# Hybrid decoder step with latent attention, memory attention and product-key experts

A Trainium2 kernel in raw Bass, and a series of changes to it. Each change is traced through the code, then its result is given.

The kernel runs one step for 512 prompt rows and 32 sample rows, with every SBUF buffer a fixed byte range of one `arena` tensor and all matmul results in eight PSUM banks called `bank`. SP issues most loads apart from those in `gather`, PE does matmuls and transposes, ACT does exponentials and most copies out of PSUM, and DVE does maxima, normalisation, residual sums and top-16 picking. Each engine has its own program, and only named semaphores order them: a producer's last instruction raises a count, and a consumer waits for the number that belongs to its trip. Attention is a software pipeline over 48 units in `ATT` that rotates over three score banks, two transpose banks and small rings such as `prb` and `prbT`. Later phases reuse the bytes of earlier ones, so the same waits also protect buffers that share addresses.

## The inputs

The reference program's inputs, by name, type and shape:

~~~text
x_prompt: float32 [1, 512, 1024]
x_sample: float32 [8, 4, 1024]
cache_kv_latent: float32 [1, 160, 128, 256]
cache_k_rope: float32 [1, 160, 128, 32]
state_pool: float32 [1, 8, 15, 512]
cache_mem_k: float32 [1, 8, 256, 4, 128]
cache_mem_v: float32 [1, 8, 256, 4, 128]
page_table: int32 [8, 16]
mem_prompt: float32 [1, 256, 1024]
attn_norm: float32 [1, 1024]
w_in: float32 [1, 1024, 4768]
q_norm: float32 [1, 384]
kv_norm: float32 [1, 256]
w_q_up: float32 [1, 384, 8, 96]
w_uk: float32 [1, 256, 8, 64]
w_uv: float32 [1, 256, 8, 64]
w_pool_grp: float32 [1, 4, 128, 128]
pool_scale: float32 [1, 512]
mem_norm: float32 [1, 1024]
w_mem_k: float32 [1, 1024, 4, 128]
w_mem_v: float32 [1, 1024, 4, 128]
w_pool_out: float32 [1, 512, 1024]
w_mla_out: float32 [1, 512, 1024]
w_x_out: float32 [1, 512, 1024]
w_o: float32 [1, 1024, 1024]
ffn_norm: float32 [1, 1024]
w_peer_q: float32 [1, 1024, 8, 256]
peer_k1: float32 [1, 128, 128]
peer_k2: float32 [1, 128, 128]
peer_u: float32 [1, 16384, 1024]
peer_v: float32 [1, 16384, 1024]
final_norm: float32 [1024]
~~~

## The kernel

This version passes the check below. Parts that the changes do not touch are left out, as marked.

~~~python
from contextlib import ExitStack
import concourse.bass as bass
from concourse import mybir
from concourse.bass import DynSlice, IndirectOffsetOnAxis
ALU = mybir.AluOpType
ACT = mybir.ActivationFunctionType
F32 = mybir.dt.float32
U32 = mybir.dt.uint32
AX_X = mybir.AxisListType.X
P = 128
D = 1024
DK = D // P
EPS = 1e-6
NS = 32
NB = 8
TS = 4
SEQ = 512
NT = NS + SEQ
HALF = NT // 2
TILES = 1 + SEQ // P
MEM = 256
HIST = 15
PG = 4
H = 8
NOPE, ROPE, VD = 64, 32, 64
QD = NOPE + ROPE
QL, KL = 384, 256
XH, XD = 4, 128
PAGES, PAGE = 16, 128
PGRP = 4
LATW = KL + ROPE
OFF_U, OFF_CQ, OFF_CKV, OFF_KR, OFF_QX, OFF_G = 0, 512, 896, 1152, 1184, 1696
EH, NKEY, TOPK = 8, 128, 16
ITS = 17
RING = 8
VCRED = 16 - RING
Q_LOADS = [0, 1, 2, 3] + list(range(16))
EARLY = 4
Q_STEPS = 6
PICK_ROW = 10
NEG = -3.0e38
MLA_SCALE = float(QD) ** -0.5
MEM_SCALE = float(XD) ** -0.5
def rows(t):
    return NS if t == 0 else P
def cols(t):
    return slice(0, NS) if t == 0 else slice(NS + (t - 1) * P, NS + t * P)
def slot(t):
    return (t - 1) % TILES
STREAM = [("qkv", 0, 256), ("qkv", 256, 256), ("qkv", 512, 160),
          ("u", 0, 256), ("u", 256, 256), ("qx", 0, 256), ("qx", 256, 256),
          ("mk", 0, 256), ("mk", 256, 256), ("mv", 0, 256), ("mv", 256, 256)]
WRING = 4
# ... lines 54 to 65 left out
UNITS = list(stream_units())
LAST_QKV = max(n for n, u in enumerate(UNITS) if u[1] == "qkv")
LAST_U = max(n for n, u in enumerate(UNITS) if u[1] == "u")
ATT = [("mla", q, h, P * (q + 1)) for q in range(4) for h in range(H)]
ATT += [("mem", q, h, MEM) for q in range(4) for h in range(XH)]
def att_groups():
    out = []
    for n, (kind, q, h, _) in enumerate(ATT):
        if h == 0:
            out.append([kind, q, n, n])
        out[-1][3] = n
    return out
GROUPS = att_groups()
GROUP_OF = {n: g for g, (_, _, a, b) in enumerate(GROUPS) for n in range(a, b + 1)}
def hybrid_step(nc, x_prompt, x_sample, cache_lat, cache_kr, state_pool, cache_mk, cache_mv, page_table,
# ... lines 81 to 84 left out
    with ExitStack() as ctx:
        sem = lambda name: ctx.enter_context(nc.semaphore(name))
        ARENA = 207 * 1024
        arena = ctx.enter_context(nc.sbuf_tensor("arena", [P, ARENA // 4], F32))
        bank = ctx.enter_context(nc.psum_tensor("bank", [P, 8, 512], F32))
        def at(kb, shape, dt=F32):
            n = 1
            for s in shape:
                n *= s
            a = int(kb * 256)
            assert a == kb * 256 and a + n <= ARENA // 4, (kb, shape)
            v = arena[:, a:a + n]
            if dt != F32:
                v = v.bitcast(dt)
            if len(shape) > 1:
                names = "abcd"[:len(shape)]
                v = v.rearrange(f"p ({' '.join(names)}) -> p {' '.join(names)}",
                                **{n: s for n, s in zip(names, shape)})
            return v
# ... lines 104 to 139 left out
        wring = at(115.75, [WRING, DK, 256])
        mnT = at(147.75, [DK, MEM])
        wqup = at(155.75, [3, 768])
        xin = at(164.75, [3, D])
# ... lines 144 to 161 left out
        qrot = at(163, [NB, H, TS])
        latT = at(164, [2, 2, 512])
        krpT = at(172, [2, 512])
        scor = at(176, [2080])
        prob = at(184.25, [2080])
        probT = at(60, [17, NS])
        olat = at(203.5, [KL])
        olatT = at(62.5 - 8.5, [2, H, NB, TS])
        osmp = at(58, [512])
        smem = at(115.75, [4, 2, 2, 512])
        smT = at(147.75, [XH, MEM])
        sms = at(151.75, [XH, MEM])
        smpT = at(155.75, [XH, 2, TS])
        smo = at(156, [512])
        kT = at(142, [H, SEQ])
        vtm = at(158, [4, 512])
        mkT = at(166, [XH, MEM])
        prb = at(170, [3, 512])
        prbT = at(176, [2, 4, P])
        otm = at(180, [2, 512])
        wmg = at(62.5, [2, 3, 12, P])
        mgT = at(98.5, [DK, NT])
        sig = at(115.5, [2, 2, HALF])
# ... lines 185 to 236 left out
        uk_mm, uk_ev, ql_mm, ql_ev = map(sem, ("uk_mm", "uk_ev", "ql_mm", "ql_ev"))
        ld_page = [sem(f"ld_page{i}") for i in range(8)]
        pt_mm, pt_ev, pt_ed, ps_mm, ps_ev, ps_max, ps_exp, pp_mm, pp_ev, pv_free, pv_mm, pv_ev, po_mm, po_ev = map(
            sem, ("pt_mm", "pt_ev", "pt_ed", "ps_mm", "ps_ev", "ps_max", "ps_exp", "pp_mm", "pp_ev", "pv_free",
                  "pv_mm", "pv_ev", "po_mm", "po_ev"))
        so_mm, so_ev, sot_mm, sot_ev = map(sem, ("so_mm", "so_ev", "sot_mm", "sot_ev"))
        ld_sm0 = 16 * PGRP * NB // 2
        (mt_mm, mt_ev, ms_mm, ms_max, ms_exp, mp_mm, mp_ev, mo_mm, mo_ev, mx_mm, mx_ev) = map(
            sem, ("mt_mm", "mt_ev", "ms_mm", "ms_max", "ms_exp", "mp_mm", "mp_ev", "mo_mm", "mo_ev",
# ... lines 246 to 270 left out
        def _(sp):
            n_store = 0
            def store(dst, src):
                nonlocal n_store
                n_store += 1
                sp.dma_start(dst, src).then_inc(stored, 16)
            def load_x(i):
                if i >= 3:
# ... lines 279 to 287 left out
            def load_stream(j):
# ... lines 289 to 292 left out
                if what in ("qkv", "u", "qx"):
                    c += {"qkv": OFF_CQ, "u": OFF_U, "qx": OFF_QX}[what]
                    src = w_in[0][:, c:c + w]
                else:
                    src = (w_mem_k if what == "mk" else w_mem_v)[0].rearrange("d h e -> d (h e)")[:, c:c + w]
                sp.dma_start(wring[:, j % WRING, :, 0:w], src.rearrange("(k p) n -> p k n", p=P)).then_inc(
                    ld_ring[j % WRING], 16)
            sp.dma_start(ident[:], c_ident.rearrange("a p n -> p a n")).then_inc(ld_const, 16)
# ... lines 301 to 324 left out
            sp.dma_start(wuv[:], w_uv[0].rearrange("(k p) h e -> p k (h e)", p=P)).then_inc(ld_w, 16)
            for j in range(4, len(STREAM)):
                load_stream(j)
            sp.wait_ge(st_ev, len(UNITS))
            for k, dst in enumerate((mk_p, mv_p)):
                store(dst[0, 0].rearrange("(m p) h e -> p m (h e)", p=P), mkv[:, k])
            sp.wait_ge(q_norm_done, 10)
            sp.wait_ge(kr_done, 1)
            for dst, src in ((lat_s[0].rearrange("b t c -> (b t) c"), cqkv[0:NS, 0, QL:QL + KL]),
                             (lat_p[0, 0].rearrange("(t p) c -> p t c", p=P), cqkv[:, 1:, QL:QL + KL]),
                             (kr_s[0].rearrange("b t c -> (b t) c"), krp[0:NS, 0, NOPE:QD]),
                             (kr_p[0, 0].rearrange("(t p) c -> p t c", p=P), krp[:, 1:, NOPE:QD])):
                sp.dma_start(dst, src).then_inc(st_lat, 16)
            sp.wait_ge(qu_mm, 2 * TILES)
            sp.dma_start(wpool[:], w_pool_grp[0].rearrange("g c d -> c g d")).then_inc(ld_pool, 16)
# ... lines 340 to 345 left out
            def load_group(b, g):
                s = (b % 2) * 4 + g
                if b >= 2:
                    sp.wait_ge(pv_free, 4 * (b - 2) + g + 1)
                for k in range(PGRP):
                    n = b * PAGES + g * PGRP + k
                    page = sp.value_load(pagetab[0:1, n:n + 1], min_val=0, max_val=cache_lat.shape[1] - 1)
                    sp.dma_start(pages[:, s, k, 0:KL],
                                 cache_lat[0][DynSlice(page, 1)].rearrange("a p c -> (a p) c")).then_inc(ld_page[s], 16)
            sp.wait_ge(ld_gain, 16 * 10)
            for b in range(NB):
                for g in range(4):
                    load_group(b, g)
            sp.wait_ge(pv_mm, NB)
            for b in range(NB):
                if b >= 4:
                    sp.wait_ge(mo_mm, b - 3)
                    sp.wait_ge(mt_mm, 2 * (b - 3))
                for k, src in enumerate((cache_mk, cache_mv)):
                    sp.dma_start(smem[:, b % 4, k], src[0, b].rearrange("(m p) h e -> p m (h e)", p=P)).then_inc(
                        ld_page[b % 4], 16)
            def load_merge(f):
                if f >= 2:
                    sp.wait_ge(mg_mm, 3 * (f - 1))
                for i, wout in enumerate((w_pool_out, w_mla_out, w_x_out)):
                    c = OFF_G + i * D + f * P
                    sp.dma_start(wmg[:, f % 2, i, 0:8], w_in[0][:, c:c + P].rearrange("(k p) n -> p k n", p=P)).then_inc(
                        ld_mg[f % 2], 16)
                    sp.dma_start(wmg[:, f % 2, i, 8:12],
                                 wout[0][:, f * P:(f + 1) * P].rearrange("(k p) n -> p k n", p=P)).then_inc(
                        ld_mg[f % 2], 16)
            sp.wait_ge(at_mm, len(ATT))
            sp.wait_ge(at_pv, len(ATT))
            sp.wait_ge(at_xm, len(GROUPS))
            sp.wait_ge(st_lat, 16 * 4)
            load_merge(0)
# ... lines 382 to 431 left out
            def gather(ring, land, k, table, ix):
                pool.sem_inc(carrier, 1)
                pool.indirect_dma_start(out=ring[:, k % RING], out_offset=None, in_=table[0],
                                        in_offset=IndirectOffsetOnAxis(ap=ix, axis=0)).then_inc(land[k % RING], 16)
# ... lines 436 to 462 left out
        def _(pe):
            def turn(dst, src, n):
                return pe.transpose(dst, src, eye[0:n, 0:n])
            def sum_k(dst, lhs, rhs, n):
                for k in range(n):
                    last = pe.matmul(dst, lhs(k), rhs(k), start=(k == 0), stop=(k == n - 1))
                return last
# ... lines 470 to 508 left out
            def turn_c(t):
# ... lines 510 to 519 left out
                for k in range(2):
                    turn(bank[:, b + 1, k * P:k * P + r], cqkv[0:r, t, QL + k * P:QL + (k + 1) * P], r)
                turn(bank[0:QD, b + 1, 2 * P:2 * P + r], krp[0:r, t], r).then_inc(c_mm, 1)
            rest = list(range(LAST_U + 1, len(UNITS)))
            for t in range(TILES):
# ... lines 525 to 528 left out
            pe.wait_ge(ld_w, 48)
            pe.wait_ge(st_ev, len(UNITS))
            pe.wait_ge(c_ev_d, TILES)
            pe.wait_ge(c_ev_a, TILES)
# ... lines 533 to 586 left out
            def page_turns(b, g):
                n = 4 * b + g
                pe.wait_ge(ld_page[n % 8], 16 * PGRP * (b // 2 + 1))
                pe.wait_ge(u_in[n % 8], 16 * PGRP * (b // 2 + 1))
                if n >= 1:
# ... lines 592 to 615 left out
            def page_probs(b):
# ... lines 617 to 620 left out
                for k in range(PAGES):
                    last = turn(bank[:, 5, k * NS:(k + 1) * NS], prob[0:NS, k * P:(k + 1) * P], NS)
                last.then_inc(pp_mm, 1)
                turn(bank[0:NS, 6, 0:NS], prob[0:NS, PAGES * P:PAGES * P + NS], NS).then_inc(pp_mm, 1)
            def page_values(b):
                pe.wait_ge(pp_ev, 2 * (b + 1))
# ... lines 627 to 636 left out
            def page_out(b):
                pe.wait_ge(pv_ev, b + 1)
                for c in range(2):
                    last = turn(bank[:, 6, 64 + c * NS:64 + (c + 1) * NS], olat[0:NS, c * P:(c + 1) * P], NS)
                last.then_inc(po_mm, 1)
            pe.wait_ge(ql_ev, 3)
# ... lines 643 to 667 left out
                                     wuv[:, c, h * VD:(h + 1) * VD], start=(c == 0), stop=(c == 1))
            last.then_inc(so_mm, 1)
            pe.wait_ge(so_ev, 1)
            for c in range(4):
                last = turn(bank[:, 4, c * NS:(c + 1) * NS], osmp[0:NS, c * P:(c + 1) * P], NS)
            last.then_inc(sot_mm, 1)
            pe.wait_ge(pt_ev, 4 * NB)
            pe.wait_ge(pt_ed, 8 * NB)
            def mem_turns(b):
                pe.wait_ge(ld_page[b % 4], ld_sm0 + 32 * (b // 4 + 1))
                if b >= 1:
                    pe.wait_ge(mt_ev, 2 * b)
                for i in range(2):
                    for k in range(4):
                        h, m = 2 * i + k // 2, k % 2
                        last = turn(bank[:, i, k * P:(k + 1) * P], smem[:, b % 4, 0, m, h * XD:(h + 1) * XD], P)
                    last.then_inc(mt_mm, 1)
            def mem_scores(b):
                pe.wait_ge(mt_ev, 2 * (b + 1))
                if b >= 1:
                    pe.wait_ge(ms_exp, XH * b)
                for h in range(XH):
                    last = pe.matmul(bank[0:TS, 2 + h // 2, (h % 2) * MEM:(h % 2 + 1) * MEM],
                                     qxT[:, h, b * TS:(b + 1) * TS], smT[:, h], start=True, stop=True)
                last.then_inc(ms_mm, 1)
            def mem_probs(b):
                pe.wait_ge(ms_exp, XH * (b + 1))
                if b >= 1:
                    pe.wait_ge(mp_ev, b)
                for h in range(XH):
                    for m in range(2):
                        last = turn(bank[:, 5, (h * 2 + m) * TS:(h * 2 + m + 1) * TS],
                                    sms[0:TS, h, m * P:(m + 1) * P], TS)
                last.then_inc(mp_mm, 1)
            def mem_values(b):
                pe.wait_ge(mp_ev, b + 1)
                if b >= 1:
                    pe.wait_ge(mo_ev, b)
                for h in range(XH):
                    for m in range(2):
                        last = pe.matmul(bank[0:TS, 6, h * XD:(h + 1) * XD], smpT[:, h, m],
                                         smem[:, b % 4, 1, m, h * XD:(h + 1) * XD],
                                         start=(m == 0), stop=(m == 1))
                last.then_inc(mo_mm, 1)
            def mem_out(b):
                pe.wait_ge(mo_ev, b + 1)
                if b >= 1:
                    pe.wait_ge(mx_ev, b)
                for c in range(4):
                    last = turn(bank[:, 7, c * TS:(c + 1) * TS], smo[0:TS, c * P:(c + 1) * P], TS)
                last.then_inc(mx_mm, 1)
            mem_turns(0)
# ... lines 720 to 732 left out
            for n in range(14):
# ... lines 734 to 736 left out
                if n < 2:
                    for k in range(4):
                        h, m = 2 * n + k // 2, k % 2
                        last = turn(bank[:, b, k * P:(k + 1) * P], mkv[:, 0, m, h * XD:(h + 1) * XD], P)
                elif n < 10:
                    h = n - 2
# ... lines 743 to 748 left out
            def att_scores(u):
                kind, q, h, L = ATT[u]
                if u >= 3:
                    pe.wait_ge(at_exp, u - 2)
                dst = bank[:, u % 3, 0:L]
                if kind == "mla":
                    pe.matmul(dst, qT[0:QD, h, cols(q + 1)], kT[0:QD, h, 0:L], start=True, stop=True).then_inc(at_mm, 1)
                else:
                    pe.matmul(dst, qxT[:, h, cols(q + 1)], mkT[:, h], start=True, stop=True).then_inc(at_mm, 1)
            def att_turn(u):
                L = ATT[u][3]
                pe.wait_ge(at_exp, u + 1)
                if u >= 2:
                    pe.wait_ge(at_te, u - 1)
                for k in range(L // P):
                    last = turn(bank[:, 3 + u % 2, k * P:(k + 1) * P], prb[:, u % 3, k * P:(k + 1) * P], P)
                last.then_inc(at_tm, 1)
            def att_values(u):
                kind, q, h, L = ATT[u]
                g = GROUP_OF[u]
                pe.wait_ge(at_te, u + 1)
                if h == 0 and g >= 2:
                    pe.wait_ge(at_oe, g - 1)
                if kind == "mla":
                    last = sum_k(bank[:, 5 + g % 2, h * VD:(h + 1) * VD], lambda k: prbT[:, u % 2, k],
                                 lambda k: vtm[:, k, h * VD:(h + 1) * VD], L // P)
                else:
                    last = sum_k(bank[:, 5 + g % 2, h * XD:(h + 1) * XD], lambda k: prbT[:, u % 2, k],
                                 lambda k: mkv[:, 1, k, h * XD:(h + 1) * XD], L // P)
                last.then_inc(at_pv, 1)
            def att_out(g):
                pe.wait_ge(at_oe, g + 1)
                if g >= 1:
                    pe.wait_ge(at_xe, g)
                for c in range(4):
                    last = turn(bank[:, 7, c * P:(c + 1) * P], otm[:, g % 2, c * P:(c + 1) * P], P)
                last.then_inc(at_xm, 1)
            pe.wait_ge(kv_ev, 14)
            pe.wait_ge(krk_done, 1)
            for u in range(len(ATT) + 5):
                if u < len(ATT):
                    att_scores(u)
                if 2 <= u <= len(ATT) + 1:
                    att_turn(u - 2)
                if 3 <= u <= len(ATT) + 2:
                    att_values(u - 3)
                for g, (_, _, _, end) in enumerate(GROUPS):
                    if u - 5 == end:
                        att_out(g)
            pe.wait_ge(at_xe, len(GROUPS))
            for n in range(3 * DK):
                f, i = n // 3, n % 3
                if i == 0:
                    pe.wait_ge(ld_mg[f % 2], 16 * 6 * (f // 2 + 1))
                if n >= 2:
                    pe.wait_ge(mg_ev, n - 1)
                src = (pyT, moT, xoT)[i]
                for half in range(2):
                    span = slice(half * HALF, (half + 1) * HALF)
                    sum_k(bank[:, 4 * (n % 2) + half, 0:HALF], lambda k: wmg[:, f % 2, i, k],
                          lambda k: xnT[:, k, span], DK)
                for half in range(2):
                    span = slice(half * HALF, (half + 1) * HALF)
                    last = sum_k(bank[:, 4 * (n % 2) + 2 + half, 0:HALF], lambda k: wmg[:, f % 2, i, 8 + k],
                                 lambda k: src[:, k, span], 4)
                last.then_inc(mg_mm, 1)
            pe.wait_ge(mg_ev, 3 * DK)
            pe.wait_ge(ld_wo, 48)
            def resid(i):
                t = (i + 1) % TILES
                for c in range(2):
                    n = 2 * i + c
                    if n >= 4:
                        pe.wait_ge(wo_ev, n - 3)
                    sum_k(bank[0:rows(t), n % 4], lambda k: mgT[:, k, cols(t)],
                          lambda k: wo[:, k, c * 512:(c + 1) * 512], DK).then_inc(wo_mm, 1)
            def turn_h(i):
                r = rows((i + 1) % TILES)
                pe.wait_ge(h_norm, i + 1)
                for c in range(2):
                    n = 2 * i + c
                    if n >= 4:
                        pe.wait_ge(hT_ev, n - 3)
                    for k in range(4):
                        last = turn(bank[:, 4 + n % 4, k * P:k * P + r], hn[0:r, i, (4 * c + k) * P:(4 * c + k + 1) * P], r)
                    last.then_inc(hT_mm, 1)
            resid(0)
            resid(1)
            pe.wait_ge(ld_keys, 32)
            for a in range(2):
                last = turn(bank[:, 7, a * P:(a + 1) * P], keys[:, a], P)
            last.then_inc(key_mm, 1)
            turn_h(0)
            pe.wait_ge(hT_ev, 2)
            for j in range(EARLY):
                pe.wait_ge(ld_pq[j % 2], 16 * (j // 2 + 1))
                sum_k(bank[:, 6, j * P:(j + 1) * P], lambda k: wpq[:, j % 2, k], lambda k: hnT[:, k, cols(1)],
                      DK).then_inc(pq_mm, 1)
            pe.wait_ge(key_ev, 1)
            pe.wait_ge(pq_ev, 1)
            for j in range(EARLY):
                last = pe.matmul(bank[:, 7, j * P:(j + 1) * P], qp[:, 0, j * P:(j + 1) * P], keysT[:, j % 2],
                                 start=True, stop=True)
            last.then_inc(sc_mm, 1)
            resid(2)
            pe.wait_ge(sc_ev, 1)
            turn_h(1)
            for i in range(3, TILES):
                resid(i)
                turn_h(i - 1)
            turn_h(TILES - 1)
            def queries(j):
                i = EARLY + j
                pe.wait_ge(ld_pq[i % 2], 16 * (i // 2 + 1))
# ... lines 863 to 867 left out
            def key_scores(j):
                pe.wait_ge(pq_ev, j + 2)
                pe.wait_ge(sc_ev, j + 1)
                for t in range(1, TILES):
                    pe.matmul(bank[:, 6, (t - 1) * P:t * P], qp[:, j % 2, cols(t)], keysT[:, j % 2], start=True, stop=True)
                pe.matmul(bank[0:NS, 7, 0:P], qp[:, j % 2, 0:NS], keysT[:, j % 2], start=True, stop=True).then_inc(sc_mm, 1)
# ... lines 874 to 900 left out
        def _(act):
            chain = 0
            def link(ins):
                nonlocal chain
                chain += 1
                ins.then_inc(act_chain, 1)
                act.wait_ge(act_chain, chain)
            def copy(dst, src, scale=1.0):
                return act.activation(dst, src, ACT.Copy, scale=scale)
            def root_mean(r, col, src, width):
                link(act.activation(junk[0:r, 0:width], src, ACT.Square, accum_out=ss[0:r, col:col + 1]))
                return act.activation(std[0:r, col:col + 1], ss[0:r, col:col + 1], ACT.Sqrt, scale=1.0 / width,
                                      bias=eps[0:r])
            act.wait_ge(zeroed, 5)
            def squares(i):
                act.wait_ge(ld_x[i % 3], 16 * (i // 3 + 1))
                r = NS if i == 0 else P
                root_mean(r, i, xin[0:r, i % 3], D).then_inc(sqrt_done, 1)
# ... lines 919 to 952 left out
            def out_c(t):
                r = rows(t)
                act.wait_ge(c_mm, 2 * (t + 1))
                b = 2 * (t % 2) + 1
                copy(cT[:, :, cols(t)], bank[:, b, 0:2 * P].rearrange("p (k r) -> p k r", k=2)[:, :, 0:r])
                copy(krT[NOPE:QD, cols(t)], bank[NOPE:QD, b, 2 * P:2 * P + r]).then_inc(c_ev_a, 1)
# ... lines 959 to 992 left out
            for c in range(2):
                src = bank[:, 4].rearrange("p (h c b t) -> p c b h t", h=H, c=2, b=NB)[:, c]
                copy(qlat[:, c], src).then_inc(ql_ev, 1)
            def turn_out(n):
                act.wait_ge(pt_mm, 3 * n + 1)
                if n >= 2:
                    act.wait_ge(ps_mm, 5 * ((n - 2) // 4) + (n - 2) % 4 + 1)
                copy(latT[:, n % 2, 0], bank[:, 0]).then_inc(pt_ev, 1)
            def score_out(b, g):
                m = 5 * b + g
                act.wait_ge(ps_mm, m + 1)
                w = 512 if g < 4 else NS
                copy(scor[0:NS, g * 512:g * 512 + w], bank[0:NS, 3 + m % 2, 0:w]).then_inc(ps_ev, 1)
            act.wait_ge(st_pool, 16 * (NB + 1))
            def page_exp(b):
                act.wait_ge(ps_max, b + 1)
                if b >= 1:
                    act.wait_ge(pp_mm, 2 * b)
                act.activation(prob[0:NS], scor[0:NS], ACT.Exp, scale=MLA_SCALE, bias=smx[0:NS, b:b + 1],
                               accum_out=ssum[0:NS, b:b + 1]).then_inc(ps_exp, 1)
# ... lines 1013 to 1029 left out
            def mem_keys_out(b):
                if b >= 1:
                    act.wait_ge(ms_mm, b)
                for i in range(2):
                    act.wait_ge(mt_mm, 2 * b + i + 1)
                    copy(smT[:, 2 * i:2 * i + 2].rearrange("p a b -> p (a b)"), bank[:, i]).then_inc(mt_ev, 1)
            mem_keys_out(0)
            for b in range(NB + 2):
                if b < NB:
                    act.wait_ge(ms_max, b + 1)
                    if b >= 1:
                        act.wait_ge(mp_mm, b)
                    for h in range(XH):
                        act.activation(sms[0:TS, h], bank[0:TS, 2 + h // 2, (h % 2) * MEM:(h % 2 + 1) * MEM], ACT.Exp,
                                       scale=MEM_SCALE, bias=mmx[0:TS, h:h + 1],
                                       accum_out=msum[0:TS, 4 * (b % 2) + h:4 * (b % 2) + h + 1]).then_inc(ms_exp, 1)
# ... lines 1046 to 1051 left out
            for n in range(14):
                act.wait_ge(kv_mm, n + 1)
                if n < 2:
                    dst, r = mkT[:, 2 * n:2 * n + 2].rearrange("p a b -> p (a b)"), P
                elif n < 10:
                    dst, r = kT[0:NOPE, n - 2], NOPE
                else:
                    dst, r = vtm[:, n - 10], P
                copy(dst, bank[0:r, n % 8]).then_inc(kv_ev, 1)
            for u in range(len(ATT) + 6):
                if u < len(ATT):
                    kind, q, h, L = ATT[u]
                    act.wait_ge(at_max, u + 1)
                    if u >= 3:
                        act.wait_ge(at_tm, u - 2)
                    act.activation(prb[:, u % 3, 0:L], bank[:, u % 3, 0:L], ACT.Exp,
                                   scale=MLA_SCALE if kind == "mla" else MEM_SCALE, bias=nmax[:, u:u + 1],
                                   accum_out=rsum[:, u:u + 1]).then_inc(at_exp, 1)
                if 2 <= u <= len(ATT) + 1:
                    L = ATT[u - 2][3]
                    act.wait_ge(at_tm, u - 1)
                    if u >= 4:
                        act.wait_ge(at_pv, u - 3)
                    copy(prbT[:, u % 2, 0:L // P].rearrange("p a b -> p (a b)"),
                         bank[:, 3 + u % 2, 0:L]).then_inc(at_te, 1)
                for g, (kind, q, _, end) in enumerate(GROUPS):
                    if u - 5 == end:
                        act.wait_ge(at_xm, g + 1)
                        dst = moT if kind == "mla" else xoT
                        copy(dst[:, :, cols(q + 1)], bank[:, 7].rearrange("p (c n) -> p c n", c=4)).then_inc(at_xe, 1)
            for n in range(3 * DK):
                act.wait_ge(mg_mm, n + 1)
                if n >= 2:
                    act.wait_ge(mg_ev, n - 1)
                b = 4 * (n % 2)
                act.activation(sig[:, n % 2], bank[:, b:b + 2, 0:HALF], ACT.Sigmoid).then_inc(mg_sig, 1)
            def resid_mean(i):
                t = (i + 1) % TILES
                act.wait_ge(wo_ev, 2 * (i + 1))
                if i >= 1:
                    act.wait_ge(h_norm, i)
                root_mean(rows(t), 0, hall[0:rows(t), i], D).then_inc(h_sqrt, 1)
            def turn_h_out(i):
                t = (i + 1) % TILES
                r = rows(t)
                for c in range(2):
                    n = 2 * i + c
                    act.wait_ge(hT_mm, n + 1)
                    copy(hnT[:, 4 * c:4 * c + 4, cols(t)],
                         bank[:, 4 + n % 4].rearrange("p (k r) -> p k r", k=4)[:, :, 0:r]).then_inc(hT_ev, 1)
            def query_out(j):
                act.wait_ge(pq_mm, EARLY + j + 1)
                act.wait_ge(sc_mm, max(j, 1))
                copy(qp[:, j % 2].rearrange("p (a b) -> p a b", a=2), bank[:, 4:6, 0:HALF]).then_inc(pq_ev, 1)
# ... lines 1106 to 1112 left out
            def picked_exp(n):
                act.wait_ge(tk_gap, n)
                act.activation(gexp[:], top[:], ACT.Exp).then_inc(tk_exp, 1)
# ... lines 1116 to 1122 left out
            def tile_copy(dst, it, done):
                act.sem_inc(carrier, 1)
                if isinstance(it, int):
                    src = hn[:, (it + 1) % 4 if it < ITS - 2 else slot(0)]
                else:
                    src = hn[:, DynSlice((it + 1) % 4, 1)].rearrange("p a d -> p (a d)")
                act.activation(dst, src, ACT.Copy).then_inc(done, 1)
            resid_mean(0)
            act.wait_ge(key_mm, 1)
            copy(keysT.rearrange("p a b -> p (a b)"), bank[:, 7, 0:2 * P]).then_inc(key_ev, 1)
            turn_h_out(0)
            act.wait_ge(pq_mm, EARLY)
            copy(qp[:, 0, 0:EARLY * P], bank[:, 6]).then_inc(pq_ev, 1)
            resid_mean(1)
            act.wait_ge(sc_mm, 1)
            copy(scores[:, 0].rearrange("p a b -> p (a b)"), bank[:, 7]).then_inc(sc_ev, 1)
            copy(hA[:], hn[:, 0]).then_inc(h_a, 1)
            resid_mean(2)
            turn_h_out(1)
            picked_exp(1)
            resid_mean(3)
            turn_h_out(2)
            resid_mean(4)
            turn_h_out(3)
            turn_h_out(4)
            act.wait_ge(hn_rep, 1)
            copy(hB[:], hn[:, 0]).then_inc(h_b, 1)
            query_out(0)
            query_out(1)
            scores_out(0)
            act.wait_ge(u_free, RING + 16)
            act.activation(act_g[:], act_a[:], ACT.Gelu).then_inc(gelu_done, 1)
            query_out(2)
            scores_out(1)
# ... lines 1157 to 1192 left out
        def _(dve):
            chain = 0
            def link(ins):
                nonlocal chain
                chain += 1
                ins.then_inc(dve_chain, 1)
                dve.wait_ge(dve_chain, chain)
# ... lines 1200 to 1202 left out
            def scale_x(i):
                r = NS if i == 0 else P
                dve.wait_ge(sqrt_done, i + 1)
                link(dve.reciprocal(rstd[0:r, i:i + 1], std[0:r, i:i + 1]))
                ts(xin[0:r, i % 3], xin[0:r, i % 3], rstd[0:r, i:i + 1], None, ALU.mult).then_inc(xs_done, 1)
            def out_x(i):
                r = NS if i == 0 else P
                for c in range(2):
                    n = 2 * i + c
                    dve.wait_ge(xT_mm, n + 1)
                    src = bank[:, n % 4].rearrange("p (k r) -> p k r", k=4)[:, :, 0:r]
                    g = (gattn if i < TILES else gmem)[:, 4 * c:4 * c + 4].unsqueeze(2).to_broadcast([P, 4, r])
                    dst = xnT[:, 4 * c:4 * c + 4, cols(i)] if i < TILES else \
                        mnT[:, 4 * c:4 * c + 4, (i - TILES) * P:(i - TILES + 1) * P]
                    tt(dst, src, g, ALU.mult).then_inc(xT_ev, 1)
            for i in range(8):
                if i < 7:
# ... lines 1220 to 1223 left out
            for t in range(TILES):
# ... lines 1225 to 1232 left out
                stt(cqkv[0:r, t, QL:QL + KL], cqkv[0:r, t, QL:QL + KL], rstd[0:r, 1:2], gkv[0:r], ALU.mult,
                    ALU.mult).then_inc(q_norm_done, 1)
            def rope(dst, src, cos, sin, ta, tb):
                half = ROPE // 2
                x1, x2 = src[..., 0:half], src[..., half:ROPE]
# ... lines 1238 to 1245 left out
            for t in range(TILES):
                r = rows(t)
                dve.wait_ge(c_mm, 2 * t + 1)
                src = bank[:, 2 * (t % 2), 0:3 * P].rearrange("p (k r) -> p k r", k=3)[:, :, 0:r]
                tt(qnT[:, :, cols(t)], src, gq.unsqueeze(2).to_broadcast([P, 3, r]), ALU.mult).then_inc(c_ev_d, 1)
            for t in range(TILES):
                r = rows(t)
# ... lines 1253 to 1260 left out
            dve.wait_ge(hi_ev, 1)
            dve.wait_ge(st_mm, len(UNITS))
            dve.wait_ge(qu_mm, 2 * TILES)
            for g in range(PG):
# ... lines 1265 to 1292 left out
            def largest(b):
                dve.wait_ge(ps_ev, 5 * (b + 1))
                new = scor[0:NS, PAGES * PAGE:PAGES * PAGE + NS]
                link(tt(new, new, smask[0:NS, b], ALU.add))
                link(dve.reduce_max(smx0[0:NS, b:b + 1], scor[0:NS], AX_X))
                ts(smx[0:NS, b:b + 1], smx0[0:NS, b:b + 1], -MLA_SCALE, None, ALU.mult).then_inc(ps_max, 1)
# ... lines 1299 to 1325 left out
            for b in range(NB + 1):
                if b < NB:
                    dve.wait_ge(ms_mm, b + 1)
                    link(dve.reduce_max(mmx0[0:TS], bank[0:TS, 2:4].rearrange("p a (h m) -> p (a h) m", h=2), AX_X))
                    if b >= 1:
                        dve.wait_ge(ms_exp, XH * b)
                    ts(mmx[0:TS], mmx0[0:TS], -MEM_SCALE, None, ALU.mult).then_inc(ms_max, 1)
                if b >= 1:
                    dve.wait_ge(mp_mm, b)
                    if b >= 2:
                        dve.wait_ge(mo_mm, b - 1)
                    dve.tensor_copy(smpT.rearrange("p h m t -> p (h m t)"), bank[:, 5, 0:XH * 2 * TS]).then_inc(mp_ev, 1)
                    s = 4 * ((b - 1) % 2)
                    if b >= 2:
                        dve.wait_ge(mo_ev, b - 1)
                    link(dve.reciprocal(mrec[0:TS], msum[0:TS, s:s + 4]))
                    dve.wait_ge(mo_mm, b)
                    if b >= 2:
                        dve.wait_ge(mx_mm, b - 1)
                    tt(smo[0:TS].rearrange("p (h e) -> p h e", h=XH), bank[0:TS, 6].rearrange("p (h e) -> p h e", h=XH),
                       mrec[0:TS].unsqueeze(2).to_broadcast([TS, XH, XD]), ALU.mult).then_inc(mo_ev, 1)
            dve.wait_ge(kv_mm, 2)
            dve.tensor_copy(kT[NOPE:QD], krT[NOPE:QD, NS:NT].unsqueeze(1).to_broadcast([ROPE, H, SEQ])).then_inc(krk_done, 1)
            for u in range(len(ATT) + 4):
                if u < len(ATT):
                    kind, q, h, L = ATT[u]
                    dve.wait_ge(at_mm, u + 1)
                    if kind == "mla":
                        d = bank[:, u % 3, L - P:L]
                        link(tt(d, d, causal[:], ALU.add))
                    link(dve.reduce_max(nmax0[:, u:u + 1], bank[:, u % 3, 0:L], AX_X))
                    ts(nmax[:, u:u + 1], nmax0[:, u:u + 1], -(MLA_SCALE if kind == "mla" else MEM_SCALE), None,
                       ALU.mult).then_inc(at_max, 1)
                for g, (kind, q, first, end) in enumerate(GROUPS):
                    if u - 4 == end:
                        n = end - first + 1
                        dve.wait_ge(at_exp, end + 1)
                        link(dve.reciprocal(rinv[:, first:end + 1], rsum[:, first:end + 1]))
                        dve.wait_ge(at_pv, end + 1)
                        if g >= 2:
                            dve.wait_ge(at_xm, g - 1)
                        tt(otm[:, g % 2].rearrange("p (h e) -> p h e", h=n),
                           bank[:, 5 + g % 2].rearrange("p (h e) -> p h e", h=n),
                           rinv[:, first:end + 1].unsqueeze(2).to_broadcast([P, n, 512 // n]), ALU.mult).then_inc(at_oe, 1)
            for n in range(3 * DK):
                f, i = n // 3, n % 3
# ... lines 1372 to 1384 left out
            for q in range(1, 4):
                dve.memset(hall[32 * q:32 * q + 32, slot(0)], 0.0)
            def resid(i):
                r = rows((i + 1) % TILES)
                for c in range(2):
                    n = 2 * i + c
                    dve.wait_ge(wo_mm, n + 1)
                    part = hall[0:r, i, c * 512:(c + 1) * 512]
                    tt(part, part, bank[0:r, n % 4], ALU.add).then_inc(wo_ev, 1)
                dve.wait_ge(h_sqrt, i + 1)
                link(dve.reciprocal(rstd[0:r, i:i + 1], std[0:r, 0:1]))
                stt(hn[0:r, i], hall[0:r, i], rstd[0:r, i:i + 1], gffn[0:r], ALU.mult, ALU.mult).then_inc(h_norm, 1)
            def step(ins):
                dve.drain()
# ... lines 1399 to 1404 left out
            def pick_sides(at_step):
                step(dve.tensor_copy(sc.rearrange("p a b -> p (a b)"),
                                     scores[:, DynSlice(at_step, 1)].rearrange("p x a b -> p (x a b)")))
                for q in range(4):
                    top16(val[:, q], vix[:, q], sc[:, q])
                step(dve.tensor_copy(vixf[:], vix[:]))
            def pick_pairs(n):
                for h in range(2):
                    step(tt(cand[:, h].rearrange("p (a b) -> p a b", a=16), val[:, 2 * h].unsqueeze(2).to_broadcast([P, 16, 16]),
                            val[:, 2 * h + 1].unsqueeze(1).to_broadcast([P, 16, 16]), ALU.add))
                for h in range(2):
                    top16(top0[:, h], sel[:, h], cand[:, h])
                tt(top[:], top0[:], top0[:, :, 0:1].to_broadcast([P, 2, 16]), ALU.subtract).then_inc(tk_gap, 1)
                ts(sela[:], sel[:], 4, None, ALU.logical_shift_right)
                step(ts(selb[:], sel[:], 15, None, ALU.bitwise_and))
                dve.tensor_copy(selaf[:], sela[:])
                step(dve.tensor_copy(selbf[:], selb[:]))
                for side, pos, dst in ((0, selaf, e1), (1, selbf, e2)):
                    step(tt(onehot[:], pos.rearrange("p a b -> p (a b)").unsqueeze(2).to_broadcast([P, 32, 16]),
                            iota16.unsqueeze(1).to_broadcast([P, 32, 16]), ALU.is_equal))
                    for h in range(2):
                        part = onehot[:, 16 * h:16 * h + 16]
                        last = tt(part, part, vixf[:, 2 * h + side].unsqueeze(1).to_broadcast([P, 16, 16]), ALU.mult)
                    step(last)
                    step(dve.reduce_sum(dst.rearrange("p a b -> p (a b)"), onehot[:], AX_X))
                stt(idN[:].rearrange("p (a b) -> p a b", a=2), e1[:], float(NKEY), e2[:], ALU.mult, ALU.add).then_inc(id_next, 1)
                dve.wait_ge(tk_exp, n)
                step(dve.reduce_sum(gs2[:, 0:2], gexp[:], AX_X))
                step(dve.reciprocal(gr2[:, 0:2], gs2[:, 0:2]))
                step(tt(gN.rearrange("p (a b) -> p a b", a=2), gexp[:], gr2[:, 0:2].unsqueeze(2).to_broadcast([P, 2, 16]),
                        ALU.mult))
# ... lines 1436 to 1442 left out
            def weights(n, diags, gates):
                dve.wait_ge(gelu_done, n)
                if diags is not None:
                    dve.wait_ge(diag_done, diags)
                tt(wts[:], act_g[:], gates, ALU.mult).then_inc(w_done, 1)
# ... lines 1448 to 1450 left out
                if isinstance(it, int):
                    y = hall[:, it % 4 if it < ITS - 1 else slot(0)]
                else:
                    y = hall[:, DynSlice(it % 4, 1)].rearrange("p a d -> p (a d)")
                tt(y, y, bank[:, 2 * b:2 * b + 2].rearrange("p a b -> p (a b)"), ALU.add).then_inc(acc_free, 1)
            def hand_over(n):
                dve.tensor_copy(idA[:], idN[:]).then_inc(id_a, 1)
                dve.tensor_copy(gB[:], gN[:, 16:32]).then_inc(g_b, 1)
            resid(0)
            resid(1)
            dve.wait_ge(sc_ev, 1)
            pick_sides(0)
            resid(2)
            pick_pairs(1)
            hand_over(1)
            dve.wait_ge(id_a, 1)
            dve.tensor_copy(idB[:], idA[:, 16:32]).then_inc(id_b, 1)
            resid(3)
            resid(4)
            dve.wait_ge(h_norm, TILES)
            for q in range(1, 4):
                last = dve.tensor_copy(hn[32 * q:32 * q + 32, slot(0)], hn[0:32, slot(0)])
            last.then_inc(hn_rep, 1)
            products(0, hA, h_a, 1)
            weights(1, None, gN[:, 0:16])
            def one_step(it):
                first = isinstance(it, int) and it == 0
                if first:
# ... lines 1479 to 1519 left out
_INS = ["x_prompt", "x_sample", "cache_kv_latent", "cache_k_rope", "state_pool", "cache_mem_k", "cache_mem_v",
# ... lines 1521 to 1523 left out
_OUTS = [(1, SEQ, D), (NB, TS, D), (1, 1, SEQ, KL), (1, 1, SEQ, ROPE), (1, 1, HIST, 512),
         (1, 1, MEM, XH, XD), (1, 1, MEM, XH, XD), (1, NB, TS, KL), (1, NB, TS, ROPE), (1, NB, HIST, 512)]
def shape_constants():
    import numpy as np
# ... lines 1528 to 1548 left out
def kernel(**inputs):
# ... lines 1550 to 1555 left out
    for name in _INS:
        a = _np.ascontiguousarray(inputs[name])
        arrays[f"in_{name}_dram"] = a
        args.append(nc.dram_tensor(f"in_{name}_dram", a.shape, _mybir.dt.from_np(a.dtype), kind="ExternalInput").ap())
    for name, a in shape_constants().items():
        arrays[f"in_{name}_dram"] = a
        args.append(nc.dram_tensor(f"in_{name}_dram", a.shape, _mybir.dt.from_np(a.dtype), kind="ExternalInput").ap())
    for i, shape in enumerate(_OUTS):
        args.append(nc.dram_tensor(f"out_{i}_dram", shape, F32, kind="ExternalOutput").ap())
# ... lines 1565 to 1568 left out
~~~

## The check

Each version is built for the chip and then run in the instruction-level simulator with its race detector on. The run must end, and the outputs must be finite and agree with the reference within bounds. A version can fail by a data race (a PSUM bank conflict among them), a semaphore race, a deadlock, NaN or inf, wrong values, a read of memory that it has not written, or a refusal by the build. The simulator fills memory that was never written with NaN and refuses most reads of bytes that still belong to an earlier tile.

## Change 1, to the kernel above

This one passes the check and is taken as given; a later change starts from it.

~~~diff
--- before.py
+++ after.py
@@ -358,12 +358,12 @@
                     load_group(b, g)
             sp.wait_ge(pv_mm, NB)
             for b in range(NB):
-                if b >= 4:
-                    sp.wait_ge(mo_mm, b - 3)
-                    sp.wait_ge(mt_mm, 2 * (b - 3))
+                if b >= 3:
+                    sp.wait_ge(mo_mm, b - 2)
+                    sp.wait_ge(mt_mm, 2 * (b - 2))
                 for k, src in enumerate((cache_mk, cache_mv)):
-                    sp.dma_start(smem[:, b % 4, k], src[0, b].rearrange("(m p) h e -> p m (h e)", p=P)).then_inc(
-                        ld_page[b % 4], 16)
+                    sp.dma_start(smem[:, b % 3, k], src[0, b].rearrange("(m p) h e -> p m (h e)", p=P)).then_inc(
+                        ld_page[b % 3], 16)
             def load_merge(f):
                 if f >= 2:
                     sp.wait_ge(mg_mm, 3 * (f - 1))
@@ -674,13 +674,13 @@
             pe.wait_ge(pt_ev, 4 * NB)
             pe.wait_ge(pt_ed, 8 * NB)
             def mem_turns(b):
-                pe.wait_ge(ld_page[b % 4], ld_sm0 + 32 * (b // 4 + 1))
+                pe.wait_ge(ld_page[b % 3], ld_sm0 + 32 * (b // 3 + 1))
                 if b >= 1:
                     pe.wait_ge(mt_ev, 2 * b)
                 for i in range(2):
                     for k in range(4):
                         h, m = 2 * i + k // 2, k % 2
-                        last = turn(bank[:, i, k * P:(k + 1) * P], smem[:, b % 4, 0, m, h * XD:(h + 1) * XD], P)
+                        last = turn(bank[:, i, k * P:(k + 1) * P], smem[:, b % 3, 0, m, h * XD:(h + 1) * XD], P)
                     last.then_inc(mt_mm, 1)
             def mem_scores(b):
                 pe.wait_ge(mt_ev, 2 * (b + 1))
@@ -706,7 +706,7 @@
                 for h in range(XH):
                     for m in range(2):
                         last = pe.matmul(bank[0:TS, 6, h * XD:(h + 1) * XD], smpT[:, h, m],
-                                         smem[:, b % 4, 1, m, h * XD:(h + 1) * XD],
+                                         smem[:, b % 3, 1, m, h * XD:(h + 1) * XD],
                                          start=(m == 0), stop=(m == 1))
                 last.then_inc(mo_mm, 1)
             def mem_out(b):
~~~

## Change 2, on top of change 1

~~~diff
--- before.py
+++ after.py
@@ -168,11 +168,11 @@
         olat = at(203.5, [KL])
         olatT = at(62.5 - 8.5, [2, H, NB, TS])
         osmp = at(58, [512])
-        smem = at(115.75, [4, 2, 2, 512])
-        smT = at(147.75, [XH, MEM])
-        sms = at(151.75, [XH, MEM])
-        smpT = at(155.75, [XH, 2, TS])
-        smo = at(156, [512])
+        smem = at(115.75, [3, 2, 2, 512])
+        smT = at(139.75, [XH, MEM])
+        sms = at(143.75, [XH, MEM])
+        smpT = at(147.75, [XH, 2, TS])
+        smo = at(148, [512])
         kT = at(142, [H, SEQ])
         vtm = at(158, [4, 512])
         mkT = at(166, [XH, MEM])
@@ -785,15 +785,15 @@
                 last.then_inc(at_xm, 1)
             pe.wait_ge(kv_ev, 14)
             pe.wait_ge(krk_done, 1)
-            for u in range(len(ATT) + 5):
+            for u in range(len(ATT) + 4):
                 if u < len(ATT):
                     att_scores(u)
+                if 1 <= u <= len(ATT):
+                    att_turn(u - 1)
                 if 2 <= u <= len(ATT) + 1:
-                    att_turn(u - 2)
-                if 3 <= u <= len(ATT) + 2:
-                    att_values(u - 3)
+                    att_values(u - 2)
                 for g, (_, _, _, end) in enumerate(GROUPS):
-                    if u - 5 == end:
+                    if u - 4 + 1 == end + 1:
                         att_out(g)
             pe.wait_ge(at_xe, len(GROUPS))
             for n in range(3 * DK):
@@ -1058,7 +1058,7 @@
                 else:
                     dst, r = vtm[:, n - 10], P
                 copy(dst, bank[0:r, n % 8]).then_inc(kv_ev, 1)
-            for u in range(len(ATT) + 6):
+            for u in range(len(ATT) + 5):
                 if u < len(ATT):
                     kind, q, h, L = ATT[u]
                     act.wait_ge(at_max, u + 1)
@@ -1067,15 +1067,15 @@
                     act.activation(prb[:, u % 3, 0:L], bank[:, u % 3, 0:L], ACT.Exp,
                                    scale=MLA_SCALE if kind == "mla" else MEM_SCALE, bias=nmax[:, u:u + 1],
                                    accum_out=rsum[:, u:u + 1]).then_inc(at_exp, 1)
-                if 2 <= u <= len(ATT) + 1:
-                    L = ATT[u - 2][3]
-                    act.wait_ge(at_tm, u - 1)
-                    if u >= 4:
-                        act.wait_ge(at_pv, u - 3)
-                    copy(prbT[:, u % 2, 0:L // P].rearrange("p a b -> p (a b)"),
-                         bank[:, 3 + u % 2, 0:L]).then_inc(at_te, 1)
+                if 1 <= u <= len(ATT):
+                    L = ATT[u - 1][3]
+                    act.wait_ge(at_tm, u)
+                    if u >= 3:
+                        act.wait_ge(at_pv, u - 2)
+                    copy(prbT[:, (u - 1) % 2, 0:L // P].rearrange("p a b -> p (a b)"),
+                         bank[:, 3 + (u - 1) % 2, 0:L]).then_inc(at_te, 1)
                 for g, (kind, q, _, end) in enumerate(GROUPS):
-                    if u - 5 == end:
+                    if u - 4 == end + 1:
                         act.wait_ge(at_xm, g + 1)
                         dst = moT if kind == "mla" else xoT
                         copy(dst[:, :, cols(q + 1)], bank[:, 7].rearrange("p (c n) -> p c n", c=4)).then_inc(at_xe, 1)
@@ -1346,7 +1346,7 @@
                        mrec[0:TS].unsqueeze(2).to_broadcast([TS, XH, XD]), ALU.mult).then_inc(mo_ev, 1)
             dve.wait_ge(kv_mm, 2)
             dve.tensor_copy(kT[NOPE:QD], krT[NOPE:QD, NS:NT].unsqueeze(1).to_broadcast([ROPE, H, SEQ])).then_inc(krk_done, 1)
-            for u in range(len(ATT) + 4):
+            for u in range(len(ATT) + 3):
                 if u < len(ATT):
                     kind, q, h, L = ATT[u]
                     dve.wait_ge(at_mm, u + 1)
@@ -1357,7 +1357,7 @@
                     ts(nmax[:, u:u + 1], nmax0[:, u:u + 1], -(MLA_SCALE if kind == "mla" else MEM_SCALE), None,
                        ALU.mult).then_inc(at_max, 1)
                 for g, (kind, q, first, end) in enumerate(GROUPS):
-                    if u - 4 == end:
+                    if u - 3 == end:
                         n = end - first + 1
                         dve.wait_ge(at_exp, end + 1)
                         link(dve.reciprocal(rinv[:, first:end + 1], rsum[:, first:end + 1]))
~~~

The change shrinks `smem` to three slots, moves `smT`, `sms`, `smpT` and `smo` down, and shortens the attention pipeline on PE, ACT and DVE by one iteration. Two things are to be checked: whether the moved buffers overlap only memory that is dead while they are live, `kT` included, and whether the shifted waits on `at_tm`, `at_te`, `at_pv`, `at_oe` and `at_xm` can all be met in order.

Three `smem` slots end at 139.75, and the four moved buffers fill 139.75 to 150. The printed earlier owners there, `wring` and `mnT`, serve the weight stream, which PE closes with `pe.wait_ge(st_ev, len(UNITS))`. The first moved write, in `mem_keys_out(0)`, waits for `mt_mm`, which PE raises behind that line. `kT` takes 142 to 158. DVE writes it after `kv_mm` is 2 and ACT from 3 on, and PE's `for n in range(14)` loop stands behind the memory section's reads, so the buffers are dead by then.

In iteration u, PE's `att_turn(u - 1)` and `att_values(u - 2)` need ACT through u - 1, and `att_out(g)` at end + 4 needs DVE's `at_oe` from end + 3. DVE needs PE's `att_scores(u)`, and at end + 3 the values of PE iteration end + 2. ACT needs DVE's maximum u, `at_tm` from PE iteration u, and `at_pv` and `at_xm` from u - 1. The order PE, DVE, ACT closes no circle. The last group, end 47, falls at 51, 50 and 52, inside ranges of 52, 51 and 53.

Verdict: it passes the check.

Result: the version passed the check.

## Change 3, to the kernel above

~~~diff
--- before.py
+++ after.py
@@ -833,7 +833,6 @@
                         last = turn(bank[:, 4 + n % 4, k * P:k * P + r], hn[0:r, i, (4 * c + k) * P:(4 * c + k + 1) * P], r)
                     last.then_inc(hT_mm, 1)
             resid(0)
-            resid(1)
             pe.wait_ge(ld_keys, 32)
             for a in range(2):
                 last = turn(bank[:, 7, a * P:(a + 1) * P], keys[:, a], P)
@@ -850,6 +849,7 @@
                 last = pe.matmul(bank[:, 7, j * P:(j + 1) * P], qp[:, 0, j * P:(j + 1) * P], keysT[:, j % 2],
                                  start=True, stop=True)
             last.then_inc(sc_mm, 1)
+            resid(1)
             resid(2)
             pe.wait_ge(sc_ev, 1)
             turn_h(1)
@@ -1058,7 +1058,7 @@
                 else:
                     dst, r = vtm[:, n - 10], P
                 copy(dst, bank[0:r, n % 8]).then_inc(kv_ev, 1)
-            for u in range(len(ATT) + 6):
+            for u in range(len(ATT) + 5):
                 if u < len(ATT):
                     kind, q, h, L = ATT[u]
                     act.wait_ge(at_max, u + 1)
@@ -1067,15 +1067,15 @@
                     act.activation(prb[:, u % 3, 0:L], bank[:, u % 3, 0:L], ACT.Exp,
                                    scale=MLA_SCALE if kind == "mla" else MEM_SCALE, bias=nmax[:, u:u + 1],
                                    accum_out=rsum[:, u:u + 1]).then_inc(at_exp, 1)
-                if 2 <= u <= len(ATT) + 1:
-                    L = ATT[u - 2][3]
-                    act.wait_ge(at_tm, u - 1)
-                    if u >= 4:
-                        act.wait_ge(at_pv, u - 3)
-                    copy(prbT[:, u % 2, 0:L // P].rearrange("p a b -> p (a b)"),
-                         bank[:, 3 + u % 2, 0:L]).then_inc(at_te, 1)
+                if 1 <= u <= len(ATT):
+                    L = ATT[u - 1][3]
+                    act.wait_ge(at_tm, u)
+                    if u >= 3:
+                        act.wait_ge(at_pv, u - 2)
+                    copy(prbT[:, (u - 1) % 2, 0:L // P].rearrange("p a b -> p (a b)"),
+                         bank[:, 3 + (u - 1) % 2, 0:L]).then_inc(at_te, 1)
                 for g, (kind, q, _, end) in enumerate(GROUPS):
-                    if u - 5 == end:
+                    if u - 4 == end + 1:
                         act.wait_ge(at_xm, g + 1)
                         dst = moT if kind == "mla" else xoT
                         copy(dst[:, :, cols(q + 1)], bank[:, 7].rearrange("p (c n) -> p c n", c=4)).then_inc(at_xe, 1)
@@ -1133,18 +1133,15 @@
             turn_h_out(0)
             act.wait_ge(pq_mm, EARLY)
             copy(qp[:, 0, 0:EARLY * P], bank[:, 6]).then_inc(pq_ev, 1)
-            resid_mean(1)
             act.wait_ge(sc_mm, 1)
             copy(scores[:, 0].rearrange("p a b -> p (a b)"), bank[:, 7]).then_inc(sc_ev, 1)
             copy(hA[:], hn[:, 0]).then_inc(h_a, 1)
-            resid_mean(2)
-            turn_h_out(1)
+            resid_mean(1)
             picked_exp(1)
-            resid_mean(3)
-            turn_h_out(2)
-            resid_mean(4)
-            turn_h_out(3)
-            turn_h_out(4)
+            for i in range(2, TILES):
+                resid_mean(i)
+                turn_h_out(i - 1)
+            turn_h_out(TILES - 1)
             act.wait_ge(hn_rep, 1)
             copy(hB[:], hn[:, 0]).then_inc(h_b, 1)
             query_out(0)
@@ -1457,16 +1454,15 @@
                 dve.tensor_copy(idA[:], idN[:]).then_inc(id_a, 1)
                 dve.tensor_copy(gB[:], gN[:, 16:32]).then_inc(g_b, 1)
             resid(0)
-            resid(1)
             dve.wait_ge(sc_ev, 1)
             pick_sides(0)
-            resid(2)
+            resid(1)
             pick_pairs(1)
             hand_over(1)
             dve.wait_ge(id_a, 1)
             dve.tensor_copy(idB[:], idA[:, 16:32]).then_inc(id_b, 1)
-            resid(3)
-            resid(4)
+            for i in range(2, TILES):
+                resid(i)
             dve.wait_ge(h_norm, TILES)
             for q in range(1, 4):
                 last = dve.tensor_copy(hn[32 * q:32 * q + 32, slot(0)], hn[0:32, slot(0)])
~~~

The change makes ACT copy `prbT` one attention iteration earlier and moves the `resid(1)` work on PE, ACT and DVE behind the first key scores. Two things are to be checked: whether ACT's earlier `at_tm` wait can always be met by PE's unchanged `att_turn(u - 2)` schedule, and whether the three reordered streams meet each other's `wo_ev`, `h_sqrt`, `h_norm` and `tk_gap` waits without a cycle.

In iteration u ACT copies unit u - 1 after `act.wait_ge(at_tm, u)`, and PE raises `at_tm` to u by `att_turn(u - 1)` in its iteration u + 1. On the way PE waits for `at_exp` up to u, from ACT iteration u - 1, for `at_te` up to u - 2, from ACT iteration u - 2, for `at_oe` from DVE iteration u - 1 or earlier, and for `at_xe` from ACT iteration u - 4 or earlier. None of these lies in ACT's iteration u, so the wait is met. The `at_pv` count u - 2 comes from PE iteration u and frees slot `(u - 1) % 2`.

DVE runs `resid(1)`, `pick_pairs(1)`, `resid(2)`; ACT runs `resid_mean(1)`, `picked_exp(1)`, `resid_mean(2)`. PE's `resid(1)` brings `wo_mm` to 4, DVE's adds bring `wo_ev` to 4, ACT gives `h_sqrt` 2 and DVE `h_norm` 2. `tk_gap` is then answered by `tk_exp`. PE's `resid(2)` needs `wo_ev` 2, from `resid(0)`. From there `resid(i)` on PE needs `wo_ev` from tile i - 2, and `turn_h(i - 1)` and `resid_mean(i)` need `h_norm` i. Every wait points to an earlier call.

Verdict: it passes the check.

Result: the version passed the check.

## Change 4, on top of change 2

~~~diff
--- before.py
+++ after.py
@@ -1058,7 +1058,7 @@
                 else:
                     dst, r = vtm[:, n - 10], P
                 copy(dst, bank[0:r, n % 8]).then_inc(kv_ev, 1)
-            for u in range(len(ATT) + 5):
+            for u in range(len(ATT) + 6):
                 if u < len(ATT):
                     kind, q, h, L = ATT[u]
                     act.wait_ge(at_max, u + 1)
@@ -1067,15 +1067,15 @@
                     act.activation(prb[:, u % 3, 0:L], bank[:, u % 3, 0:L], ACT.Exp,
                                    scale=MLA_SCALE if kind == "mla" else MEM_SCALE, bias=nmax[:, u:u + 1],
                                    accum_out=rsum[:, u:u + 1]).then_inc(at_exp, 1)
-                if 1 <= u <= len(ATT):
-                    L = ATT[u - 1][3]
-                    act.wait_ge(at_tm, u)
-                    if u >= 3:
-                        act.wait_ge(at_pv, u - 2)
-                    copy(prbT[:, (u - 1) % 2, 0:L // P].rearrange("p a b -> p (a b)"),
-                         bank[:, 3 + (u - 1) % 2, 0:L]).then_inc(at_te, 1)
+                if 2 <= u <= len(ATT) + 1:
+                    L = ATT[u - 2][3]
+                    act.wait_ge(at_tm, u - 1)
+                    if u >= 4:
+                        act.wait_ge(at_pv, u - 3)
+                    copy(prbT[:, u % 2, 0:L // P].rearrange("p a b -> p (a b)"),
+                         bank[:, 3 + u % 2, 0:L]).then_inc(at_te, 1)
                 for g, (kind, q, _, end) in enumerate(GROUPS):
-                    if u - 4 == end + 1:
+                    if u - 5 == end:
                         act.wait_ge(at_xm, g + 1)
                         dst = moT if kind == "mla" else xoT
                         copy(dst[:, :, cols(q + 1)], bank[:, 7].rearrange("p (c n) -> p c n", c=4)).then_inc(at_xe, 1)
~~~

The change returns ACT's attention loop to copying unit `u - 2` into `prbT`, while PE turns unit `u - 1` and DVE keeps its shorter lag. Two things are to be checked: whether PE's `at_te` wait in `att_values(u - 2)` can be met by an ACT iteration that does not itself wait on later PE work, and whether `prbT` and bank slots `3 + u % 2` name the same unit on both engines.

In iteration u, PE calls `att_scores(u)`, `att_turn(u - 1)` and then `att_values(u - 2)`, which waits for `at_te` u - 1. That count comes from ACT's copy of unit u - 2 in ACT iteration u. Ahead of the copy ACT does exponential u, which needs DVE's maximum u, and so `att_scores(u)`, already issued by PE, and `at_tm` u - 2 from PE iteration u - 2. The copy needs `at_tm` u - 1 from PE iteration u - 1 and `at_pv` u - 3 from PE iteration u - 2. DVE's group at end + 3 needs values from PE iteration end + 2. ACT's output at end + 5 needs `att_out(g)` from PE iteration end + 4. No wait points to PE work behind `att_values(u - 2)`.

ACT names `prbT[:, u % 2]` and bank `3 + u % 2` for unit u - 2, and u and u - 2 have the same parity. PE's functions index by the unit itself, so unit v uses v % 2 on both engines. `att_turn(v)` waits for `at_te` v - 1, so the bank's unit v - 2 is copied. The copy of v waits for `at_pv` v - 1, so `prbT`'s unit v - 2 is consumed.

Verdict: it passes the check.

Result: the version passed the check.

## Change 5, on top of change 2

~~~diff
--- before.py
+++ after.py
@@ -785,15 +785,15 @@
                 last.then_inc(at_xm, 1)
             pe.wait_ge(kv_ev, 14)
             pe.wait_ge(krk_done, 1)
-            for u in range(len(ATT) + 4):
+            for u in range(len(ATT) + 5):
                 if u < len(ATT):
                     att_scores(u)
-                if 1 <= u <= len(ATT):
-                    att_turn(u - 1)
                 if 2 <= u <= len(ATT) + 1:
-                    att_values(u - 2)
+                    att_turn(u - 2)
+                if 3 <= u <= len(ATT) + 2:
+                    att_values(u - 3)
                 for g, (_, _, _, end) in enumerate(GROUPS):
-                    if u - 4 + 1 == end + 1:
+                    if u - 5 == end:
                         att_out(g)
             pe.wait_ge(at_xe, len(GROUPS))
             for n in range(3 * DK):
@@ -833,7 +833,6 @@
                         last = turn(bank[:, 4 + n % 4, k * P:k * P + r], hn[0:r, i, (4 * c + k) * P:(4 * c + k + 1) * P], r)
                     last.then_inc(hT_mm, 1)
             resid(0)
-            resid(1)
             pe.wait_ge(ld_keys, 32)
             for a in range(2):
                 last = turn(bank[:, 7, a * P:(a + 1) * P], keys[:, a], P)
@@ -1133,18 +1132,15 @@
             turn_h_out(0)
             act.wait_ge(pq_mm, EARLY)
             copy(qp[:, 0, 0:EARLY * P], bank[:, 6]).then_inc(pq_ev, 1)
-            resid_mean(1)
             act.wait_ge(sc_mm, 1)
             copy(scores[:, 0].rearrange("p a b -> p (a b)"), bank[:, 7]).then_inc(sc_ev, 1)
             copy(hA[:], hn[:, 0]).then_inc(h_a, 1)
-            resid_mean(2)
-            turn_h_out(1)
+            resid_mean(1)
             picked_exp(1)
-            resid_mean(3)
-            turn_h_out(2)
-            resid_mean(4)
-            turn_h_out(3)
-            turn_h_out(4)
+            for i in range(2, TILES):
+                resid_mean(i)
+                turn_h_out(i - 1)
+            turn_h_out(TILES - 1)
             act.wait_ge(hn_rep, 1)
             copy(hB[:], hn[:, 0]).then_inc(h_b, 1)
             query_out(0)
~~~

The change returns PE's attention loop to its longer lag, deletes PE's `resid(1)` call before the `ld_keys` wait, and reorders ACT's residual calls around `picked_exp(1)`. Two things are to be checked: whether PE still produces every bank and `wo_mm` count that DVE's `resid` consumes, and whether ACT's order of `picked_exp(1)` and `resid_mean(2)` agrees with DVE's order of `pick_pairs(1)` and `resid(2)`.

PE now calls `resid(0)`, then `resid(2)` after the key scores, and never `resid(1)`. `wo_mm` reaches 2, and `resid(2)` raises it to 3 and 4 with sums in banks 0 and 1. DVE's `resid(1)` waits for 3 and 4 and reads banks 2 and 3. Merging wrote only columns 0:272 of bank 2. Columns 384:512 were last written for attention unit 29, an `mla` unit with L = 512 and 29 % 3 = 2, where DVE added `causal` in place. The lines that fill `causal` are left out; its masked entries are -1.0e30. DVE adds them to `hall`, and ACT's `resid_mean(1)` takes `ACT.Square` of that tile. About 1e60 exceeds fp32, so the squares are infinite.

ACT runs `picked_exp(1)` before `resid_mean(2)`, while DVE runs `resid(2)` before `pick_pairs(1)`. DVE would wait for `h_sqrt` 3 from `resid_mean(2)`, and ACT for `tk_gap` 1 from `pick_pairs(1)`: a circle, and a second fault. ACT reaches it only after `resid_mean(1)`, so the infinite squares are met first.

Verdict: it produces NaN or inf.

Result: the version produced NaN or inf.

~~~text
NonfiniteError: dt.float32@arena_set+43776:[[52992, 128], [1, 1024]]_acted has 8128 nonfinite elements, 6.201171875%
~~~
